# One hybrid transformer layer with three attention branches and gated feed-forward

A Trainium2 kernel in Tile, and a series of changes to it. Each change is traced through the code, then its result is given.

The kernel computes a layer of 512 tokens: memory, MoBA and forgetting attention, each scaled by a tanh gate, an output projection with residual, and a gated feed-forward block. Most matrix products run on TensorE in three passes over hi and lo parts of each operand, accumulating in eight PSUM banks of tags `m` and `a`. All weight matrices but those of the feed-forward block are listed in `pieces`; they are loaded in the order of their due points, split into hi and lo in list order, and handed out by `take` strictly in list order. Nearly all SBUF data lives in 47 slots of tag `u`. `later` counts calls of `run_due`, `beside` queues attention and other side steps to run between matmuls, and dependencies on the tiles supply the semaphore waits.

## The inputs

The reference program's inputs, by name, type and shape:

~~~text
x: float32 [1, 512, 1024]
mem: float32 [1, 256, 1024]
g_mix: float32 [1, 1024]
w_in: float32 [1, 1024, 6664]
b_forget: float32 [1, 8]
g_q_moba: float32 [1, 64]
g_k_moba: float32 [1, 64]
g_q_fox: float32 [1, 64]
g_k_fox: float32 [1, 64]
g_q_mem: float32 [1, 128]
g_k_mem: float32 [1, 128]
g_mem: float32 [1, 1024]
w_mem_kv: float32 [1, 1024, 1024]
w_br_moba: float32 [1, 512, 1024]
w_br_fox: float32 [1, 512, 1024]
w_br_mem: float32 [1, 512, 1024]
w_out: float32 [1, 1024, 1024]
g_ffn: float32 [1, 1024]
w_gate: float32 [1, 1024, 2816]
w_up: float32 [1, 1024, 2816]
w_down: float32 [1, 2816, 1024]
~~~

## The kernel

This version passes the check below. Parts that the changes do not touch are left out, as marked.

~~~python
from collections import deque
from contextlib import ExitStack
import numpy as np
import concourse.bass as bass
import concourse.tile as tile
from concourse import mybir
from concourse._compat import with_exitstack
from concourse.masks import make_identity
F32 = mybir.dt.float32
F32R = mybir.dt.float32r
AF = mybir.ActivationFunctionType
OP = mybir.AluOpType
AX = mybir.AxisListType
P = 128
S = 512
NT = S // P
M = 256
MT = M // P
D = 1024
KD = D // P
DFF = 2816
KF = DFF // P
EPS = 1e-6
BIG = 1e30
SLOT = 1056
NSLOT = 47
Q_M, K_M, V_M, Q_F, K_F, V_F, Q_C, A_M, A_F, A_C = (
    0, 512, 1024, 1536, 2048, 2560, 3080, 3592, 4616, 5640)
PASSES = ((0, 0), (0, 1), (1, 0))
def f32(ap):
    return ap.bitcast(F32)
@with_exitstack
def hybrid_layer(ctx, tc, rope, x, mem, g_mix, w_in, b_forget, g_q_moba, g_k_moba, g_q_fox,
# ... lines 34 to 37 left out
    consts = ctx.enter_context(tc.tile_pool(name="consts", bufs=1))
    U = ctx.enter_context(tc.tile_pool(name="u", bufs=1))
    small = ctx.enter_context(tc.tile_pool(name="small", bufs=6))
    psum = ctx.enter_context(tc.tile_pool(name="psum", bufs=1, space=bass.MemoryType.PSUM))
    dram = ctx.enter_context(tc.tile_pool(name="dram", bufs=1, space=bass.MemoryType.DRAM))
    ctx.enter_context(tc.manual_schedule())
    def slot(name, dt=F32):
        return U.tile([P, SLOT], dt, name=name, tag="u", bufs=NSLOT)
    table = [None]
    def use_table(name):
        if table[0] != name:
            act.preload_act_table_set(name)
            table[0] = name
    halves = {}
    def half_slot(name):
        t = halves.pop(name, None)
        if t is not None:
            return t[:, 512:1024]
        halves[name] = t = slot(name)
        return t[:, :512]
    BANKS = {"m": 3, "a": 5}
    def bank(tag):
        return psum.tile([P, 512], F32, name="ps_" + tag, tag=tag, bufs=BANKS[tag])
    def sm(name, w, bufs=6):
        return small.tile([P, w], F32, name=name, tag=name, bufs=bufs)
    def dsrc(t, offset, pattern):
        return bass.AP(tensor=t.tensor, offset=t.offset + offset, ap=pattern)
    pieces = []
    due = {}
    def cols(w, kh, ncols, col, width):
        return dsrc(w, kh * 4 * P * ncols + col, [[ncols, P], [P * ncols, 4], [1, width]])
    def plan_cols(w, rows, ncols, col, width):
        for kh in range(rows // P // 4):
            pieces.append(("load", cols(w, kh, ncols, col, width), 4, width))
    def plan_unit(col1, col2):
        i = len(pieces)
        a = {(c, kh): cols(w_in, kh, DIN, (col1, col2)[c], 256) for c in range(2) for kh in range(2)}
        pieces.extend([("load", a[0, 0], 4, 256), ("load", a[0, 1], 4, 256),
                       ("pair", (a[1, 0], a[1, 1]), 4, 256), ("sum", (i + 2, i), 4, 256),
                       ("sum", (i + 3, i + 1), 4, 256),
                       ("pair", (a[1, 0], a[0, 0]), 4, 256), ("load", a[1, 1], 4, 256)])
        due.update({i + 2: i - 5, i: i - 4, i + 1: i - 3, i + 5: i - 2, i + 6: i + 3})
    DIN = w_in.shape[2]
    for c in (0, 256):
        plan_cols(w_mem_kv, D, 1024, c, 256)
    for c in (512, 768):
        plan_cols(w_mem_kv, D, 1024, c, 256)
    for c in (0, 256):
        plan_cols(w_in, D, DIN, Q_C + c, 256)
    def plan_gate(a, c):
        plan_cols(w_in, D, DIN, a + 256 * c, 256)
    def plan_branch(wb, c):
        plan_cols(wb, 512, D, 256 * c, 256)
    def plan_gates(a, wb, chunks):
        for c in chunks:
            plan_gate(a, c)
            plan_branch(wb, c)
    for c in (0, 1):
        plan_gate(A_C, c)
    plan_unit(K_M, Q_M)
    plan_unit(V_M, V_M + 256)
    for c in (0, 1):
        plan_branch(w_br_mem, c)
    plan_gates(A_C, w_br_mem, (2,))
    plan_unit(K_M + 256, Q_M + 256)
    plan_gates(A_C, w_br_mem, (3,))
    plan_cols(w_in, D, DIN, V_F + 256, 264)
    plan_cols(w_in, D, DIN, K_F + 256, 256)
    plan_cols(w_in, D, DIN, Q_F + 256, 256)
    plan_gates(A_M, w_br_moba, (0, 1))
    for b in (K_F, Q_F, V_F):
        plan_cols(w_in, D, DIN, b, 256)
    plan_gates(A_M, w_br_moba, (2, 3))
    plan_gates(A_F, w_br_fox, (0, 1, 2, 3))
    for c in range(0, D, 256):
        plan_cols(w_out, D, D, c, 256)
    raws, split, used = {}, {}, {}
    st = {"load": 0, "split": 0, "take": 0, "stage": 0}
    HALVES = 8
    RAW_AHEAD = 3
    loads = sorted((i for i, piece in enumerate(pieces) if piece[0] != "sum"),
                   key=lambda i: due.get(i, i - RAW_AHEAD))
    for piece in pieces:
        if piece[0] == "sum":
            for i in piece[1]:
                used[i] = used.get(i, 0) + 1
    w_lows = deque()
    def load_next():
        i = loads[st["load"]]
        st["load"] += 1
        kind, src, nk, w = pieces[i]
        r = raws[i] = slot("w_raw")
        dst = r[:, :nk * w].rearrange("p (k c) -> p k c", k=nk)
        if kind == "pair":
            nc.sync.dma_start(dst, src[0])
            nc.gpsimd.dma_start(dst, src[1], accum_op=OP.add)
        else:
            nc.sync.dma_start(dst, src)
    def load_due():
        while st["load"] < len(loads):
            i = loads[st["load"]]
            if due.get(i, i - RAW_AHEAD) > st["split"]:
                return
            load_next()
    def drop(i):
        used[i] = used.get(i, 0) - 1
        if used[i] < 0:
            raws.pop(i)
    def split_next(least=0):
        if w_lows:
            w_lows.popleft()()
        i = st["split"]
        if i >= len(pieces) or i >= st["take"] + max(pace["ahead"], least):
            return
        kind, src, nk, w = pieces[i]
        n = nk * w
        if kind == "sum" and i not in raws:
            r = raws[i] = slot("w_sum")
            dve.tensor_tensor(r[:, :n], raws[src[0]][:, :n], raws[src[1]][:, :n], op=OP.add)
            for j in src:
                drop(j)
# ... lines 159 to 166 left out
        act.activation(hi[:, c], r[:, c], AF.Copy)
        def low():
            dve.tensor_tensor(lo[:, c], r[:, c], f32(hi[:, c]), op=OP.subtract)
        if i < HALVES:
# ... lines 171 to 182 left out
    def take(n):
        while st["split"] < st["take"] + n:
            split_next(n)
        while w_lows:
            w_lows.popleft()()
        run_pend()
        got = [split.pop(st["take"] + j) for j in range(n)]
        st["take"] += n
        return got
# ... lines 192 to 194 left out
    QUANTUM = 1300
    pend = []
    def run_pend():
        for fn in pend:
            fn()
        pend.clear()
    def run_due():
        due = [d for d in deferred if d[0] <= 1]
        deferred[:] = [[d[0] - 1, d[1]] for d in deferred if d[0] > 1]
        for d in due:
            d[1]()
    def tick():
# ... lines 207 to 216 left out
        run_pend()
    def mm(ps, lhsT, rhs, n, start, stop):
        if pace["ns"] >= QUANTUM:
            pace["ns"] = 0
            tick()
        pe.matmul(ps, lhsT, rhs, start=start, stop=stop)
        pace["ns"] += n * 0.42
    def flush_side():
# ... lines 225 to 229 left out
        for _ in range(2):
            run_due()
            run_pend()
    def beside(steps, rate):
        side.extend((rate, fn) for fn in steps)
    def later(n, fn):
        deferred.append([n, fn])
    def evac_split(hi, lo, src, scale=None, late=False):
        if scale is None:
            act.activation(hi, src, AF.Copy)
            def low():
                dve.tensor_tensor(lo, src, f32(hi), op=OP.subtract)
        else:
            act.activation(hi, src, AF.Copy, scale=scale)
            def low():
                dve.scalar_tensor_tensor(lo, src, scale, f32(hi), op0=OP.mult, op1=OP.subtract)
        if late:
            pend.append(low)
        else:
            low()
# ... lines 250 to 253 left out
        def by_rows(o, i):
            o3, i3 = (q.rearrange("p (t h) -> p t h", h=nh) for q in (o, i))
            dve.tensor_tensor(o3, i3, rows[:, :, None].to_broadcast([P, w // nh, nh]), op=OP.mult)
# ... lines 257 to 261 left out
        def estimate():
            use_table("natural_log_exp_and_others")
            act.activation(a, v, AF.Ln)
            act.activation(y0, a, AF.Exp, scale=-0.5)
# ... lines 266 to 278 left out
    grow_mem = consts.tile([8, P], F32, name="grow_mem")
    nc.scalar.dma_start(grow_mem, g_mem.rearrange("o (k p) -> (o k) p", p=P))
    mem_h, x_t = [], []
    def load_mem(half):
        r = slot("mem_h")
        v = r[:, :1024].rearrange("p (t d) -> p t d", t=MT)
        nc.sync.dma_start(v, mem[0, :, half * 512:(half + 1) * 512].rearrange("(t p) d -> p t d", p=P))
        mem_h.append(v)
    def load_x():
        r = slot("x_t")
        t = len(x_t)
        nc.sync.dma_start(r[:, :D], x[0, t * P:(t + 1) * P, :])
        x_t.append(r)
# ... lines 292 to 297 left out
    ident = consts.tile([P, P], F32, name="ident")
    make_identity(nc, ident)
    NG = 22
    GMIX, GFFN, GQF, GQM, GQC, GKF, GKM, GKC = 0, 8, 16, 17, 18, 19, 20, 21
    grow = consts.tile([NG, P], F32, name="grow")
# ... lines 303 to 306 left out
    for r, g in ((GQF, g_q_fox), (GQM, g_q_moba), (GKF, g_k_fox), (GKM, g_k_moba)):
        nc.gpsimd.dma_start(grow[r:r + 1].rearrange("o (a d) -> o a d", a=2),
                            dsrc(g, 0, [[64, 1], [0, 2], [1, 64]]))
    nc.gpsimd.dma_start(grow[GQC:GQC + 1], g_q_mem)
    nc.gpsimd.dma_start(grow[GKC:GKC + 1], g_k_mem)
    rope_t = consts.tile([P, NT, 32], F32, name="rope_t")
    nc.gpsimd.dma_start(rope_t, rope)
    grot = consts.tile([P, 2, 16], F32, name="grot")
    nc.gpsimd.dma_start(grot[:, 0], dsrc(g_q_moba, 0, [[0, P], [1, 16]]))
    nc.gpsimd.dma_start(grot[:, 1], dsrc(g_k_moba, 0, [[0, P], [1, 16]]))
    bfor = consts.tile([P, 8], F32, name="bfor")
    nc.gpsimd.dma_start(bfor, dsrc(b_forget, 0, [[0, P], [1, 8]]))
    mz = consts.tile([P, 512], F32, name="mz")
    pool.memset(mz, 0.0)
    pool.affine_select(mz[:, 384:512], mz[:, 384:512], pattern=[[-1, P]], compare_op=OP.is_ge,
                       fill=BIG, base=0, channel_multiplier=1)
    gcol_mem = consts.tile([P, 8], F32, name="gcol_mem")
    gcol = consts.tile([P, NG], F32, name="gcol")
    gneg = consts.tile([P, NG], F32, name="gneg")
    cg = consts.tile([P, 2, NT, 16], F32, name="cg")
    sg = consts.tile([P, 2, NT, 16], F32, name="sg")
    tp = bank("a")
    pe.transpose(tp[:, :8], grow_mem, ident[:8, :8])
    dve.tensor_copy(gcol_mem, tp[:, :8])
    mhT = []
    def turn_mem(half):
        banks = [bank("a"), bank("a")]
        mslots = [slot("mhT", F32R) for _ in range(2)]
        for b in range(2):
            for kk in range(2):
                for t in range(MT):
                    k = 2 * b + kk
                    pe.transpose(banks[b][:, kk * 256 + t * P:kk * 256 + (t + 1) * P],
                                 mem_h[half][:, t, k * P:(k + 1) * P], ident)
        for kk in range(2):
            for b in range(2):
                k = 4 * half + 2 * b + kk
                hi, lo = (mslots[b][:, kk * 512 + o:kk * 512 + o + 256] for o in (0, 256))
                evac_split(hi, lo, banks[b][:, kk * 256:(kk + 1) * 256], gcol_mem[:, k:k + 1])
        for b in range(2):
            for kk in range(2):
                mhT.append(tuple(mslots[b][:, kk * 512 + o:kk * 512 + o + 256] for o in (0, 256)))
    ssp, ssm = sm("ssp", 4, 1), sm("ssm", 2, 1)
    def mem_square(t, half):
        act.activation(half_slot("sqm"), mem_h[half][:, t, :], AF.Square,
                       accum_out=ssp[:, 2 * t + half:2 * t + half + 1])
    def small_gains():
        tg = bank("a")
        pe.transpose(tg[:, :NG], grow, ident[:NG, :NG])
        dve.tensor_copy(gcol, tg[:, :NG])
        for a in (0, 64):
            dve.memset(gcol[a:a + 16, GQM:GQM + 1], 1.0)
            dve.memset(gcol[a:a + 16, GKM:GKM + 1], 1.0)
        dve.tensor_scalar(gcol[:, GQF:GQM + 1], gcol[:, GQF:GQM + 1], -(64.0 ** -0.5), None, op0=OP.mult)
        dve.tensor_scalar(gcol[:, GQC:GQC + 1], gcol[:, GQC:GQC + 1], -(128.0 ** -0.5), None, op0=OP.mult)
        dve.tensor_scalar(gneg, gcol, -1.0, None, op0=OP.mult)
        for j in range(2):
            g = grot[:, j:j + 1, :].to_broadcast([P, NT, 16])
            pool.tensor_tensor(cg[:, j], rope_t[:, :, 0:16], g, op=OP.mult)
            for a in (0, 8):
                g8 = grot[:, j:j + 1, 8 - a:16 - a].to_broadcast([P, NT, 8])
                pool.tensor_tensor(sg[:, j, :, a:a + 8], rope_t[:, :, 16 + a:24 + a], g8, op=OP.mult)
    def tok_group(lhs, t, W, n, tag="m"):
        ps = bank(tag)
        nk = len(lhs)
        for k in range(nk):
            for a, b in PASSES:
                mm(ps[:, :n], lhs[k][a][:, t * P:(t + 1) * P], W[k // 4][b][:, k % 4, :n], n,
                   (k == 0 and (a, b) == PASSES[0]), (k == nk - 1 and (a, b) == PASSES[-1]))
        return ps
    def mem_groups():
        ps = [bank("m"), bank("m")]
        for half in range(2):
            W = take(1)[0]
            for t in range(MT):
                for k in range(4 * half, 4 * half + 4):
                    for a, b in PASSES:
                        mm(ps[t][:, :256], mhT[k][a][:, t * P:(t + 1) * P], W[b][:, k % 4, :], 256,
                           (k == 0 and (a, b) == PASSES[0]), (k == KD - 1 and (a, b) == PASSES[-1]))
        return ps
    def head_chunk(lhs, ntok, d, kind, gc, dst, blk0, lag=9, pre=None, rows=None):
        if lhs is not None:
            W = take(2)
        nh = 256 // d
        raw = slot("raw")
        ss = sm("ss", 16, 4)
        for t in range(ntok):
            ps = tok_group(lhs, t, W, 256) if lhs is not None else pre[t]
            r = raw[:, t * 256:(t + 1) * 256]
            act.activation(r, ps[:, :256], AF.Copy)
            sq = small.tile([P, 256], F32, name="sq", tag="sq", bufs=2)
            act.activation(sq, r, AF.Square)
            pend.append(lambda t=t, sq=sq: dve.tensor_reduce(
                ss[:, t * nh:(t + 1) * nh], sq.rearrange("p (h d) -> p h d", h=nh),
                axis=AX.X, op=OP.add))
        head_rest(raw, ss, ntok, d, kind, gc, dst, blk0, lag, rows=rows)
    def head_rest(raw, ss, ntok, d, kind, gc, dst, blk0, lag, rows=None, e=2, gains=None):
        nh = 256 // d
        w = ntok * nh
        if rows is not None:
            e = lag - 5
        rs = rsqrt(ss[:, :w], 1.0 / d, w, e, rows=rows, nh=nh)
# ... lines 409 to 414 left out
        def rotate():
            j = 0 if gc == GQM else 1
            r4 = raw[:, :ntok * 256].rearrange("p (t h d) -> p t h d", t=ntok, h=nh)
            tmp = small.tile([P, ntok, nh, 16], F32, name="rtmp", tag="rtmp", bufs=2)
# ... lines 419 to 425 left out
        later(e + 3, lambda: norm(0, 2))
        if ntok == NT:
            later(e + 4, lambda: norm(2, 4))
        if kind == "rope":
            later(e + 5, rotate)
        def turn_pair(blk):
            tb = bank("a")
            for tt in range(ntok):
                pe.transpose(tb[:, tt * P:(tt + 1) * P],
                             raw[:, tt * 256 + blk * P:tt * 256 + (blk + 1) * P], ident)
            if gc in (GQM, GQF):
                o = slot("qT", F32R)
                dst[blk0 + blk] = o
                o2 = [(o[:, 0:512], o[:, 0:512]), (o[:, 512:1024], o[:, 512:1024])]
            else:
                ks = [slot("kT", F32R), slot("kT", F32R)]
                dst[blk0 + blk] = ks
                o2 = [(k[:, 0:512], k[:, 512:1024]) for k in ks]
            for h, (hi, lo) in enumerate(o2):
                r = slice(64 * h, 64 * h + 64)
                act.activation(hi[r], tb[r], AF.Copy, scale=g[r])
            for h, (hi, lo) in enumerate(o2):
                r = slice(64 * h, 64 * h + 64)
                q = slice(64 - 64 * h, 128 - 64 * h)
                dve.scalar_tensor_tensor(lo[q if gc in (GQM, GQF) else r], tb[r], g[r],
                                         f32(hi[r]), op0=OP.mult, op1=OP.subtract)
            if gc not in (GQM, GQF):
                def double():
                    nc.gpsimd.dma_start(ks[0][64:128, :1024], ks[0][0:64, :1024])
                    nc.gpsimd.dma_start(ks[1][0:64, :1024], ks[1][64:128, :1024])
                later(1, double)
        def turn(blk):
            if d == 64:
                return turn_pair(blk)
            tb = bank("a")
            w = ntok * P
            for tt in range(ntok):
                pe.transpose(tb[:, tt * P:(tt + 1) * P],
                             raw[:, tt * 256 + blk * P:tt * 256 + (blk + 1) * P], ident)
            o = slot("qkT", F32R)
            evac_split(o[:, :w], o[:, w:2 * w], tb[:, :w], g)
            dst[blk0 + blk] = (o[:, :w], o[:, w:2 * w])
        later(lag, lambda: turn(0))
        later(lag + 1, lambda: turn(1))
    QC, KC, VC = {}, {}, {}
    QM, KM, VM = {}, {}, {}
    QF, KF_, VF = {}, {}, {}
    hT = []
    ssx = sm("ssx", NT, 1)
    def square_x(t):
        act.activation(slot("junk")[:, :D], x_t[t][:, :D], AF.Square, accum_out=ssx[:, t:t + 1])
    def scale_x(t):
        r = rsx[t // 2][:, t % 2:t % 2 + 1]
        e = pool if t < 2 else dve
        e.tensor_scalar(x_t[t][:, :D], x_t[t][:, :D], r, 1.0, op0=OP.mult, op1=OP.mult)
    rsx = {}
    def rms_x(half):
        rsx[half] = rsqrt(ssx[:, 2 * half:2 * half + 2], 1.0 / D, 2, 1)
        later(4, lambda: scale_x(2 * half))
        later(4, lambda: scale_x(2 * half + 1))
# ... lines 486 to 493 left out
    def whole_h(k):
        if k % 2 == 0:
            xf32.append(slot("xf"))
        hi, lo = hT[k]
        dve.tensor_tensor(xf32[-1][:, k % 2 * 512:(k % 2 + 1) * 512], f32(hi), f32(lo), op=OP.add)
    def th_quarter(kh, th, j):
        return xf32[2 * kh + j][:, :1024].rearrange("p (k t) -> p k t", k=2)[
            :, :, th * 256:(th + 1) * 256]
    def th_sum(name, j):
        def part(n):
            return TH[n][:, :1024].rearrange("p (k t) -> p k t", k=4)[:, 2 * j:2 * j + 2]
# ... lines 505 to 541 left out
    RIGHT = {"M1": "B11", "M2": "B21", "M3": "B22", "M4": "T4", "M5": "T1", "M6": "N2", "M7": "T3"}
    LEFT = {"M1": "A11", "M2": "A12", "M3": "S4", "M4": "A22", "M5": "S1", "M6": "S2", "M7": "S3"}
    ORDER = ("M1", "M2", "M5", "M6", "M3", "M7", "M4")
    def tok_unit(done):
        banks, raw = {}, {}
        z = half_slot("zs")
        def after(m):
            if m == "M1":
                act.activation(z, banks.pop(m), AF.Copy)
            elif m == "M2":
                raw[0] = slot("raw")
                add(raw[0][:, 0:512], banks.pop(m), z)
            elif m == "M6":
                add(z, banks.pop(m), z)
                add(raw[0][:, 512:1024], banks["M5"], z)
            elif m == "M3":
                add(raw[0][:, 512:1024], banks.pop(m), raw[0][:, 512:1024])
                done[0](raw[0])
            elif m == "M7":
                add(z, banks.pop(m), z)
                raw[1] = slot("raw")
                add(raw[1][:, 512:1024], banks.pop("M5"), z)
            elif m == "M4":
                add(raw[1][:, 0:512], banks.pop(m), z)
                done[1](raw[1])
        for m in ORDER:
            W = take(1)[0]
            ps = banks[m] = bank("a" if m == "M5" else "m")
            for t2 in range(2):
                for k in range(4):
                    for a, b in PASSES:
                        mm(ps[:, t2 * 256:(t2 + 1) * 256], right_of(RIGHT[m], k, a, t2), W[b][:, k, :],
                           256, (k == 0 and (a, b) == PASSES[0]), (k == 3 and (a, b) == PASSES[-1]))
            later(1, lambda m=m: after(m))
    def add(o, a, b):
        dve.tensor_tensor(o, a, b, op=OP.add)
    def heads_of(kind, gc, dst, blk0, gains=None):
        def done(raw):
            sq = slot("sqh")
            ss = sm("ss", 16, 4)
            later(1, lambda: act.activation(sq[:, :1024], raw[:, :1024], AF.Square))
            later(2, lambda: dve.tensor_reduce(
                ss, sq[:, :1024].rearrange("p (h d) -> p h d", d=64), axis=AX.X, op=OP.add))
            head_rest(raw, ss, NT, 64, kind, gc, dst, blk0, 13, e=3, gains=gains)
        return done
    def values_of(V, pairs):
        def part(raw, p, a, th):
            src = raw[:, th * 512:(th + 1) * 512].rearrange("p (t c) -> p t c", t=2)[
                :, :, a * P:(a + 1) * P].rearrange("p t (s d) -> p t s d", s=2)
            hi, lo = (V[p][:, 2 * th:2 * th + 2, c, :] for c in (slice(0, 4, 3), slice(1, 3)))
            act.activation(hi, src, AF.Copy)
            dve.tensor_tensor(lo, src, f32(hi), op=OP.subtract)
        def done(raw):
            n = 1
            for a, p in enumerate(pairs):
                V[p] = slot("v", F32R)[:, :1024].rearrange("p (j s d) -> p j s d", j=4, s=4)
                for th in range(2):
                    later(n, lambda p=p, a=a, th=th: part(raw, p, a, th))
                    n += 1
        return done
    def idle():
        pass
    rs_mem = sm("rsm", MT, 1)
    def rms_mem():
        dve.tensor_reduce(ssm, ssp.rearrange("p (t a) -> p t a", a=2), axis=AX.X, op=OP.add)
        rsqrt(ssm, 1.0 / D, 2, 1, out=rs_mem)
    def both(f, *args):
        return lambda: [f(*a) for a in args]
    def last_square(t):
        square_x(t)
        rms_x(t // 2)
    beside([both(mem_square, (0, 0), (1, 0)), lambda: square_x(0), lambda: last_square(1),
            both(mem_square, (0, 1), (1, 1)), lambda: square_x(2), lambda: last_square(3),
            rms_mem, small_gains, idle, idle]
           + [both(turn_x, (k,), (k + 1,)) for k in range(0, KD, 2)], 1.0)
    split_next()
    split_next()
    turn_mem(0)
    turn_mem(1)
    for c in range(2):
        pre = mem_groups()
        head_chunk(None, MT, 128, "plain", GKC, KC, 2 * c, lag=22, pre=pre, rows=rs_mem)
    vslots = [slot("memv", F32R) for _ in range(MT)]
    for c in range(2):
        pre = mem_groups()
        for t in range(MT):
            ps = pre[t]
            hi, lo = (vslots[t][:, o + c * 256:o + (c + 1) * 256] for o in (0, 512))
            evac_split(hi, lo, ps[:, :256], rs_mem[:, t:t + 1])
    flush_side()
    sums_of_h(1)
    for c in range(2):
        head_chunk(hT, NT, 128, "plain", GQC, QC, 2 * c)
    YC, YM, YF = {}, {}, {}
    def mem_attention():
# ... lines 637 to 651 left out
        def exps(h, u):
            pt, ps, mn, sume, rc = state["p", h, u]
            for i2 in range(2):
                act.activation(pt[:, i2 * 256:(i2 + 1) * 256], ps[:, i2 * 256:(i2 + 1) * 256], AF.Exp,
                               scale=-1.0, bias=mn[:, i2:i2 + 1], accum_out=sume[:, i2:i2 + 1])
            def scale():
                dve.reciprocal(rc, sume)
                for i2 in range(2):
# ... lines 660 to 663 left out
        def turn(h, u):
            if u == 0:
                state["t", h] = slot("memph", F32R), slot("mempl", F32R)
            pt = state.pop(("p", h, u))[0]
            tb = bank("a")
            for j in range(2):
                for i2 in range(2):
                    pe.transpose(tb[:, j * 256 + i2 * P:j * 256 + (i2 + 1) * P],
                                 pt[:, i2 * 256 + j * P:i2 * 256 + (j + 1) * P], ident)
            hi, lo = (t[:, :1024].rearrange("p (j q) -> p j q", j=2)[:, :, u * 256:(u + 1) * 256]
                      for t in state["t", h])
            evac_split(hi, lo, tb.rearrange("p (j q) -> p j q", j=2), late=True)
        def values(h):
            PT = state.pop(("t", h))
# ... lines 678 to 702 left out
    def attention(pairs, Q, K, V, Y, bias, sign=None):
# ... lines 704 to 733 left out
        def exps(p, s, i):
            nk = (i + 1) * P
            pt, mn, sume, rc = state["p", p, s, i]
            act.activation(pt[:, :nk], pt[:, :nk], AF.Exp, scale=-1.0, bias=mn, accum_out=sume)
            def scale():
                dve.reciprocal(rc, sume)
                pool.tensor_scalar(pt[:, :nk], pt[:, :nk], rc, 1.0, op0=OP.mult, op1=OP.mult)
            later(1, scale)
        def turn(p, s, i):
            half = i // 2
            if i % 2 == 0:
                if half == 0:
                    t = slot("pt0", F32R)[:, :1024].rearrange("p (a j q) -> p a j q", a=2, j=2)
                    state["t", p, s, half] = t[:, 0], t[:, 1]
                else:
                    state["t", p, s, half] = tuple(
                        slot("pt1", F32R)[:, :1024].rearrange("p (j q) -> p j q", j=4)
                        for _ in range(2))
                for t in state["t", p, s, half]:
                    pool.memset(f32(t[:, i + 1, 0:P]), 0.0)
            pt = state.pop(("p", p, s, i))[0]
            tb = bank("a")
            for j in range(i + 1):
                pe.transpose(tb[:, j * P:(j + 1) * P], pt[:, j * P:(j + 1) * P], ident)
            o = (i % 2) * P
            hi, lo = (t[:, :i + 1, o:o + P] for t in state["t", p, s, half])
            evac_split(hi, lo, tb[:, :(i + 1) * P].rearrange("p (j q) -> p j q", q=P), late=True)
        def values(p, s, half):
            PT = state.pop(("t", p, s, half))
# ... lines 763 to 776 left out
                def finish():
                    o = slot("yT", F32R)
                    evac_split(o[:, :512], o[:, 512:1024], y32, sign, late=True)
                    Y[p] = (o[:, :512], o[:, 512:1024])
# ... lines 781 to 784 left out
        LAG = 4
# ... lines 786 to 802 left out
    def v_chunk(V, pairs, n=256, extra=None):
        W = take(2)
# ... lines 805 to 822 left out
    def gate_part(bi, jc):
        W = take(2)
        th = gates[bi, jc] = slot("th")
        for f in range(2):
            ps = bank("m")
            feat_group(W, f, hT, ps)
            use_table("exp_and_others")
            act.activation(th[:, f * 512:(f + 1) * 512], ps, AF.Tanh, scale=0.5)
    def branch_part(bi, Y, jc):
        if bi == 0:
            acc[jc] = slot("acc")
        th = gates.pop((bi, jc))
        W = take(1)
        if any(p not in Y for p in range(4)):
            flush_side()
        rhs = [Y[p] for p in range(4)]
        for f in range(2):
            ps = bank("m")
            feat_group(W, f, rhs, ps)
            t = th[:, f * 512:(f + 1) * 512]
            a = acc[jc][:, f * 512:(f + 1) * 512]
            if bi == 0:
                dve.scalar_tensor_tensor(a, t, 1.0, ps, op0=OP.add, op1=OP.mult)
                continue
            dve.scalar_tensor_tensor(t, t, 1.0, ps, op0=OP.add, op1=OP.mult)
            if bi == 1:
                pool.tensor_tensor(a, a, t, op=OP.add)
                continue
            dve.tensor_tensor(a, a, t, op=OP.add)
            o = slot("mg", F32R)
            hi, lo = o[:, :512], o[:, 512:1024]
            act.activation(hi, a, AF.Copy, scale=0.5)
            dve.scalar_tensor_tensor(lo, a, 0.5, f32(hi), op0=OP.mult, op1=OP.subtract)
            mg[2 * jc + f] = (hi, lo)
    def gate_chunk(bi, Y, jc):
        gate_part(bi, jc)
        branch_part(bi, Y, jc)
    later(11, lambda: beside(mem_attention(), 0.8))
    for jc in (0, 1):
        gate_part(0, jc)
    tok_unit((heads_of("rope", GKM, KM, 0), heads_of("rope", GQM, QM, 0, gneg)))
    tok_unit((values_of(VM, (0, 1)), values_of(VM, (2, 3))))
    later(4, lambda: beside(attention((0, 1), QM, KM, VM, YM, None), 0.75))
    for jc in (0, 1):
        branch_part(0, YC, jc)
    gate_chunk(0, YC, 2)
    tok_unit((heads_of("rope", GKM, KM, 2), heads_of("rope", GQM, QM, 2, gneg)))
    xf32.clear()
    TH.clear()
    right_h.clear()
    later(17, lambda: beside(attention((2, 3), QM, KM, VM, YM, None, -1.0), 0.9))
    gate_chunk(0, YC, 3)
    z = consts.tile([P, NT, 8], F32, name="z")
    bias = {}
    def forget(t, ps):
        dve.tensor_tensor(z[:, t, :], ps[:, 256:264], bfor, op=OP.add)
        if t == NT - 1:
            w = NT * 8
            zf = z.rearrange("p t h -> p (t h)")
            a, e, s, q, r = (small.tile([P, w], F32, name="lf" + str(j), tag="lf" + str(j), bufs=1)
                             for j in range(5))
            def f1():
                act.activation(a, zf, AF.Abs)
                act.activation(e, a, AF.Exp, scale=-1.0)
            def f2():
                dve.tensor_scalar(a, e, 2.0, None, op0=OP.add)
# ... lines 889 to 892 left out
            def f3(ns):
                for n in ns:
                    dve.tensor_tensor(r, r, q, op=OP.mult)
                    dve.tensor_scalar(r, r, 1.0 / n, None, op0=OP.add)
            def f4():
                dve.scalar_tensor_tensor(r, r, 2.0, s, op0=OP.mult, op1=OP.mult)
                dve.scalar_tensor_tensor(r, zf, 0.0, r, op0=OP.min, op1=OP.subtract)
            def cum():
# ... lines 901 to 907 left out
                cd = dram.tile([8, 512], F32, name="cum_d")
# ... lines 909 to 911 left out
            later(2, f2)
            for j, n in enumerate((13, 11, 9, 7, 5, 3, 1)):
                later(3 + j, lambda n=n: f3((n,)))
            later(10, f4)
            later(12, cum)
    state_c = []
    def load_bias(h):
        b = bias[h] = slot("ckb")
        nc.scalar.dma_start(b[:, :512], state_c[0][h:h + 1, :].to_broadcast([P, 512]))
    def mask_bias(h):
        b = bias[h]
        pool.tensor_tensor(b[:, 512:1024].rearrange("p (a k) -> p a k", a=4),
                           b[:, :512].rearrange("p (a k) -> p a k", a=4),
                           mz[:, None, 384:512].to_broadcast([P, 4, P]), op=OP.add)
    v_chunk(VF, (2, 3), 264, forget)
    head_chunk(hT, NT, 64, "plain", GKF, KF_, 2)
    head_chunk(hT, NT, 64, "plain", GQF, QF, 2)
    for h in (4, 5, 6, 7):
        load_bias(h)
    for h in (4, 5, 6, 7):
        later(h, lambda h=h: mask_bias(h))
    later(12, lambda: beside(attention((2, 3), QF, KF_, VF, YF, bias), 0.65))
    for jc in (0, 1):
        gate_chunk(1, YM, jc)
    head_chunk(hT, NT, 64, "plain", GKF, KF_, 0)
    head_chunk(hT, NT, 64, "plain", GQF, QF, 0)
    for h in (0, 1, 2, 3):
        load_bias(h)
    v_chunk(VF, (0, 1))
    for h in (0, 1, 2, 3):
        later(h + 1, lambda h=h: mask_bias(h))
    later(4, lambda: beside(attention((0, 1), QF, KF_, VF, YF, bias), 1.0))
    for jc in (2, 3):
        gate_chunk(1, YM, jc)
    G1, G2, TT, T4 = {}, {}, {}, {}
    TAG = {"M1": "a", "M2": "m", "M5": "a", "M6": "m", "M3": "m", "M7": "a", "M4": "a"}
    NU = DFF // 256
    FIRST = ((0, "M1"), (0, "M2"), (1, "M1"), (1, "M2"), (0, "M3"), (1, "M3"), (0, "M5"), (0, "M6"),
             (1, "M5"), (1, "M6"), (0, "M7"), (1, "M7"), (0, "M4"), (1, "M4"))
    B, L, H, banks, got, Z = {}, {}, {}, {}, {}, {}
    def full(t):
        return t[:, :1024]
    def quarter(t):
        return t[:, :1024].rearrange("p (k t) -> p k t", k=4)
    PLACE = {"S1": (0, 1), "S3": (0, 1), "A11": (0, 0), "A12": (1, 0), "A22": (1, 1)}
    def load_quarters(u, names):
        f0 = 256 * u
        def quarter_of(e, t, kh, fh, **how):
            for g, w in enumerate((w_gate, w_up)):
                e.dma_start(
                    t[:, g * 512:(g + 1) * 512].rearrange("p (k c) -> p k c", k=4),
                    dsrc(w, kh * 512 * DFF + f0 + fh * P, [[DFF, P], [P * DFF, 4], [1, P]]), **how)
        for name in names:
            t = L[u, name] = slot("wq")
            quarter_of(nc.sync, t, *PLACE[name])
        for name, kh, fh in (("S1", 1, 1), ("S3", 0, 0)):
            if name in names:
                quarter_of(nc.gpsimd, L[u, name], kh, fh, accum_op=OP.add)
    def load_unit(u):
        load_quarters(u, ("S1", "S3", "A11", "A12", "A22"))
    def sums(u, name):
        a, b = {"S2": ("S1", "A11"), "S4": ("S2", "A12")}[name]
        t = L[u, name] = slot("ws")
        dve.tensor_tensor(full(t), full(L[u, a]), full(L[u, b]), op=OP.add)
    def split_op(u, m, delay=None):
        r = L[u, LEFT[m]]
        hi, lo = slot("wh", F32R), slot("wl", F32R)
        act.activation(full(hi), full(r), AF.Copy)
        def low():
            dve.tensor_tensor(full(lo), full(r), f32(full(hi)), op=OP.subtract)
        if delay is None:
            pend.append(low)
        else:
            later(delay, low)
        H[u, m] = full(hi), full(lo)
    for jc in range(4):
        if jc == 2:
            load_unit(0)
        if jc == 3:
            later(2, lambda: split_op(0, "M1", 1))
            later(4, lambda: split_op(0, "M2", 1))
            later(6, lambda: sums(0, "S2"))
            later(8, lambda: split_op(0, "M5", 1))
        gate_chunk(2, YF, jc)
    use_table("natural_log_exp_and_others")
    mgl = [mg[j] for j in range(KD)]
    x1 = []
    for t in range(NT):
        r = slot("x1")
        nc.sync.dma_start(r[:, :D], x[0, t * P:(t + 1) * P, :])
        x1.append(r)
    ss2 = consts.tile([P, NT, 4], F32, name="ss2")
    def out_sum(t, c, ps):
        xs = x1[t][:, c * 256:(c + 1) * 256]
        dve.tensor_tensor(xs, ps[:, :256], xs, op=OP.add)
        sq = small.tile([P, 256], F32, name="sq", tag="sq", bufs=2)
        act.activation(sq, xs, AF.Square, accum_out=ss2[:, t, c:c + 1])
    def out_group(t, c, W):
        out_sum(t, c, tok_group(mgl, t, W, 256))
    def out_pair(t, c, W):
        ps = {u: bank("m") for u in (t, t + 1)}
        for ks in (range(KD - 1), (KD - 1,)):
            for u in ps:
                for k in ks:
                    for a, b in PASSES:
                        mm(ps[u][:, :256], mgl[k][a][:, u * P:(u + 1) * P], W[k // 4][b][:, k % 4, :],
                           256, (k == 0 and (a, b) == PASSES[0]),
                           (k == KD - 1 and (a, b) == PASSES[-1]))
        for u in ps:
            out_sum(u, c, ps[u])
    h2, Xf = {}, {}
    x1_d = dram.tile([NT, P, D], F32, name="x1_d")
# ... lines 1024 to 1047 left out
    def right_split(name, x, parts=1, sign=1.0):
        hi, lo = slot("xh", F32R), slot("xl", F32R)
        w = 1024 // parts
        for c in (slice(o, o + w) for o in range(0, 1024, w)):
            act.activation(hi[:, c], x[:, c], AF.Copy, scale=sign)
            if sign == 1.0:
                dve.tensor_tensor(lo[:, c], x[:, c], f32(hi[:, c]), op=OP.subtract)
            else:
                dve.scalar_tensor_tensor(lo[:, c], x[:, c], sign, f32(hi[:, c]), op0=OP.mult,
                                         op1=OP.subtract)
        B[name] = full(hi), full(lo)
    T = {}
    def right_sum(name, a, b, op):
        T[name] = slot("xt")
        dve.tensor_tensor(full(T[name]), full(a), full(b), op=op)
    for c in range(2):
        Ws = take(2)
        if c == 0:
            later(2, lambda: split_op(0, "M4", 1))
            later(4, lambda: sums(0, "S4"))
            later(6, lambda: split_op(0, "M7", 1))
        else:
            load_quarters(1, ("A11", "A12"))
            later(2, lambda: split_op(0, "M6", 1))
            later(5, lambda: split_op(0, "M3", 1))
        for t in range(0, NT, 2):
            out_pair(t, c, Ws)
    W2, W3 = take(2), take(2)
    pace["ahead"] = 0
    for t in range(NT):
        if t == 2:
            load_quarters(1, ("S1", "S3", "A22"))
        out_group(t, 2, W2)
        out_group(t, 3, W3)
        norm2(t)
        if t == 2:
# ... lines 1084 to 1086 left out
    while deferred:
        run_due()
        run_pend()
    use_table("silu_and_others")
    def product(u, m, hooks):
        ps = banks[u, m] = bank(TAG[m])
        w = [a.rearrange("p (g k c) -> p g k c", g=2, k=4) for a in H.pop((u, m))]
        r = [quarter(a) for a in B[RIGHT[m]]]
        n = 0
        hooks = deque(hooks)
        for g in range(2):
            for k in range(4):
# ... lines 1099 to 1137 left out
    def glu(u, j):
        z = Z[u, j][:, :1024].rearrange("p (t g c) -> p t g c", t=2, g=2)
        act.activation(z[:, :, 0, :], z[:, :, 0, :], AF.Silu, scale=1.0 - 2 * j)
    def pairs_of(t, ne=2):
        return t[:, :ne * 512].rearrange("p (e t c) -> p e t c", e=ne, t=2)
    def glu_mul(u, j):
        z = Z.pop((u, j))[:, :1024].rearrange("p (t g c) -> p t g c", t=2, g=2)
        G = (G1, G2)[j]
# ... lines 1146 to 1149 left out
    NPAIR = (NU + 1) // 2
    def units(p):
        return min(2, NU - 2 * p)
# ... lines 1153 to 1164 left out
    DOWN = {"A11": (0, 0), "A12": (0, 1), "A21": (1, 0), "A22": (1, 1)}
# ... lines 1166 to 1183 left out
    def low_down(p, m):
        for fn in lows.pop((p, m)):
            fn()
    def left_down(p, m):
# ... lines 1188 to 1190 left out
        act.activation(hi[:, :w], r[:, :w], AF.Copy)
        def low():
            lo = slot("dl", F32R)
            dve.tensor_tensor(lo[:, :w], r[:, :w], f32(hi[:, :w]), op=OP.subtract)
            HD[p, m] = hi, lo
        lows.setdefault((p, m), []).append(low)
    def right_down(p, m):
# ... lines 1198 to 1209 left out
        act.activation(hi, x, AF.Copy, scale=-1.0 if name == "N2" else 1.0)
        def low():
            if name == "N2":
                dve.scalar_tensor_tensor(lo, x, -1.0, f32(hi), op0=OP.mult, op1=OP.subtract)
# ... lines 1214 to 1217 left out
    TAG_D = {"M1": "aa", "M5": "mm", "M6": "ma", "M2": "aa", "M3": "aa", "M7": "aa", "M4": "aa"}
    def down(p, m, hooks=(), t2s=(0, 1)):
        if p == 0 and 0 in t2s:
            acc_d[m] = [bank(tag) for tag in TAG_D[m]]
# ... lines 1222 to 1239 left out
    def halves_of(t):
        return t[:, :1024].rearrange("p (t d) -> p t d", t=2)
    def x1_quarter(th, dh):
        return x1_d[2 * th:2 * th + 2, :, dh * 512:(dh + 1) * 512].rearrange("t p d -> p t d")
    def store_quarter(z, th, dh, t2=None):
        for t in range(2) if t2 is None else (t2,):
            r = (2 * th + t) * P
            nc.sync.dma_start(out[0, r:r + P, dh * 512:(dh + 1) * 512], halves_of(z)[:, t])
    def residual(z, th, dh):
        nc.gpsimd.dma_start(halves_of(z), x1_quarter(th, dh), accum_op=OP.add)
# ... lines 1250 to 1284 left out
    def finish_down(t2):
        x = zd["x21"]
        dve.tensor_tensor(halves_of(x)[:, t2], halves_of(x)[:, t2], acc_d["M4"][t2], op=OP.subtract)
        store_quarter(x, 0, 1, t2)
    order = list(FIRST) + [(u, m) for u in range(2, NU) for m in ORDER]
    n_up = len(order)
    LAST = 3
# ... lines 1292 to 1360 left out
_INS = ['x', 'mem', 'g_mix', 'w_in', 'b_forget', 'g_q_moba', 'g_k_moba', 'g_q_fox', 'g_k_fox',
        'g_q_mem', 'g_k_mem', 'g_mem', 'w_mem_kv', 'w_br_moba', 'w_br_fox', 'w_br_mem', 'w_out',
        'g_ffn', 'w_gate', 'w_up', 'w_down']
_OUTS = [((1, 512, 1024), 'float32')]
def kernel(**inputs):
# ... lines 1366 to 1371 left out
    args.append(nc.dram_tensor("const_rope", rope.shape, F32, kind="ExternalInput").ap())
    for name in _INS:
        a = np.ascontiguousarray(inputs[name])
        arrays[f"in_{name}_dram"] = a
        args.append(nc.dram_tensor(f"in_{name}_dram", a.shape, mybir.dt.from_np(a.dtype),
                                   kind="ExternalInput").ap())
    for i, (shape, dtype) in enumerate(_OUTS):
        dt = mybir.dt.from_np(np.dtype(dtype))
        args.append(nc.dram_tensor(f"out_{i}_dram", shape, dt, kind="ExternalOutput").ap())
# ... lines 1381 to 1385 left out
~~~

## The check

Each version is built for the chip and then run in the instruction-level simulator with its race detector on. The run must end, and the outputs must be finite and agree with the reference within bounds. A version can fail by a data race (a PSUM bank conflict among them), a semaphore race, a deadlock, NaN or inf, wrong values, a read of memory that it has not written, or a refusal by the build. The simulator fills memory that was never written with NaN and refuses most reads of bytes that still belong to an earlier tile. Tile gives a tile its slot at its first write; tiles of one tag take their slots in the order in which the code first writes them, while other ready work may be reordered; a deadlock over slots is found when the kernel is built.

## Change 1, to the kernel above

~~~diff
--- before.py
+++ after.py
@@ -104,7 +104,10 @@
     plan_cols(w_in, D, DIN, V_F + 256, 264)
     plan_cols(w_in, D, DIN, K_F + 256, 256)
     plan_cols(w_in, D, DIN, Q_F + 256, 256)
-    plan_gates(A_M, w_br_moba, (0, 1))
+    for c in (0, 1):
+        plan_gate(A_M, c)
+    for c in (0, 1):
+        plan_branch(w_br_moba, c)
     for b in (K_F, Q_F, V_F):
         plan_cols(w_in, D, DIN, b, 256)
     plan_gates(A_M, w_br_moba, (2, 3))
~~~

The change plans the weight pieces of the first two A_M gates together, followed by the two matching w_br_moba branches, instead of alternating gate and branch. Two things are to be checked: whether w_raw slots of tag u are freed before later first writes need them, and whether each take made under gate_chunk(1, YM, jc) receives the pieces planned for it.

`plan_cols` makes `rows // P // 4` pieces, so each gate gives two and each branch one: six pieces, all `"load"` of 4 blocks by 256 columns, at the same six indices. `loads` sorts by `due.get(i, i - RAW_AHEAD)`, which looks only at the index, and `load_next` writes one `w_raw` slot per piece. Number, size and order of those slots do not depend on which matrix a piece names.

`take` pops `split` by index from `st["take"]`. The six now lie as gate 0 in two halves, gate 1 in two halves, branch 0, branch 1. `gate_chunk(1, YM, 0)` takes gate 0's two pieces in `gate_part`; then `take(1)` in `branch_part` gets gate 1's first half and multiplies it with YM. `gate_chunk(1, YM, 1)` uses gate 1's second half and branch 0 as its gate, then branch 1.

All six pieces have one shape, so nothing refuses the build. `acc[0]` and `acc[1]` collect wrong products, and `mg` carries them through the projection into the output.

Verdict: it gives wrong values.

Result: the version gave wrong values.

~~~text
output 0 (1, 512, 1024): relative error 1.027e-01 (under 2e-2 is asked for); farthest at (0, 458, 422): 7.865934371948242 for 6.099207401275635
~~~

## Change 2, to the kernel above

~~~diff
--- before.py
+++ after.py
@@ -930,9 +930,11 @@
         load_bias(h)
     for h in (4, 5, 6, 7):
         later(h, lambda h=h: mask_bias(h))
-    later(12, lambda: beside(attention((2, 3), QF, KF_, VF, YF, bias), 0.65))
+    later(15, lambda: beside(attention((2, 3), QF, KF_, VF, YF, bias), 0.7))
     for jc in (0, 1):
-        gate_chunk(1, YM, jc)
+        gate_part(1, jc)
+    for jc in (0, 1):
+        branch_part(1, YM, jc)
     head_chunk(hT, NT, 64, "plain", GKF, KF_, 0)
     head_chunk(hT, NT, 64, "plain", GQF, QF, 0)
     for h in (0, 1, 2, 3):
~~~

The change runs gate_part(1, jc) for both chunks before branch_part(1, YM, jc) for both, and starts the fox attention of pairs (2, 3) at later(15) with rate 0.7. Two things are to be checked: whether the order of take calls matches the order plan_gates(A_M, w_br_moba, (0, 1)) puts in pieces, and whether that attention's steps finish before the slots they read are reused.

`plan_gates(A_M, w_br_moba, (0, 1))` alternates: two pieces of gate 0, one of branch 0, two of gate 1, one of branch 1. `take(n)` pops `split` at `st["take"] + j` and knows nothing of the matrix. The calls now ask for 2, 2, 1, 1. `gate_part(1, 0)` gets gate 0. `gate_part(1, 1)` gets branch 0 and the first half of gate 1. `branch_part(1, YM, 0)` gets the second half of gate 1, and `branch_part(1, YM, 1)` gets branch 1.

So `gates[1, 1]` is a tanh of the wrong product, and `acc[0]` gains YM times gate weights. Each of these six pieces is 4 blocks by 256 columns, so the build accepts it, and after six pieces the order agrees again.

`later(15, ...)` only moves attention steps in the code. A slot of tag `u` passes on when every access of its tile is done, and `branch_part` calls `flush_side()` while YF lacks a pair. Reuse damages nothing; the swapped weights alone make the values wrong.

Verdict: it gives wrong values.

Result: the version gave wrong values.

~~~text
output 0 (1, 512, 1024): relative error 1.022e-01 (under 2e-2 is asked for); farthest at (0, 53, 449): -0.05184638500213623 for 1.8184257745742798
~~~

## Change 3, to the kernel above

~~~diff
--- before.py
+++ after.py
@@ -73,10 +73,11 @@
         i = len(pieces)
         a = {(c, kh): cols(w_in, kh, DIN, (col1, col2)[c], 256) for c in range(2) for kh in range(2)}
         pieces.extend([("load", a[0, 0], 4, 256), ("load", a[0, 1], 4, 256),
-                       ("pair", (a[1, 0], a[1, 1]), 4, 256), ("sum", (i + 2, i), 4, 256),
+                       ("add", (a[1, 0], a[1, 1]), 4, 256),
+                       ("add", (a[0, 0], a[1, 0], a[1, 1]), 4, 256),
                        ("sum", (i + 3, i + 1), 4, 256),
-                       ("pair", (a[1, 0], a[0, 0]), 4, 256), ("load", a[1, 1], 4, 256)])
-        due.update({i + 2: i - 5, i: i - 4, i + 1: i - 3, i + 5: i - 2, i + 6: i + 3})
+                       ("add", (a[1, 0], a[0, 0]), 4, 256), ("load", a[1, 1], 4, 256)])
+        due.update({i + 2: i - 4, i: i - 4, i + 1: i - 3, i + 3: i - 4, i + 5: i - 1, i + 6: i + 3})
     DIN = w_in.shape[2]
     for c in (0, 256):
         plan_cols(w_mem_kv, D, 1024, c, 256)
@@ -128,9 +129,10 @@
         kind, src, nk, w = pieces[i]
         r = raws[i] = slot("w_raw")
         dst = r[:, :nk * w].rearrange("p (k c) -> p k c", k=nk)
-        if kind == "pair":
+        if kind == "add":
             nc.sync.dma_start(dst, src[0])
-            nc.gpsimd.dma_start(dst, src[1], accum_op=OP.add)
+            for more in src[1:]:
+                nc.gpsimd.dma_start(dst, more, accum_op=OP.add)
         else:
             nc.sync.dma_start(dst, src)
     def load_due():
@@ -870,7 +872,7 @@
     xf32.clear()
     TH.clear()
     right_h.clear()
-    later(17, lambda: beside(attention((2, 3), QM, KM, VM, YM, None, -1.0), 0.9))
+    later(19, lambda: beside(attention((2, 3), QM, KM, VM, YM, None, -1.0), 1.0))
     gate_chunk(0, YC, 3)
     z = consts.tile([P, NT, 8], F32, name="z")
     bias = {}
@@ -930,9 +932,11 @@
         load_bias(h)
     for h in (4, 5, 6, 7):
         later(h, lambda h=h: mask_bias(h))
-    later(12, lambda: beside(attention((2, 3), QF, KF_, VF, YF, bias), 0.65))
+    later(15, lambda: beside(attention((2, 3), QF, KF_, VF, YF, bias), 0.7))
     for jc in (0, 1):
-        gate_chunk(1, YM, jc)
+        gate_part(1, jc)
+    for jc in (0, 1):
+        branch_part(1, YM, jc)
     head_chunk(hT, NT, 64, "plain", GKF, KF_, 0)
     head_chunk(hT, NT, 64, "plain", GQF, QF, 0)
     for h in (0, 1, 2, 3):
~~~

The change forms one more sum per plan_unit with accumulating DMAs, chaining two adds, retimes two attention starts, and runs both gate_part(1, jc) calls before both branch_part(1, YM, jc) calls. Two things are to be checked: whether successive accumulating DMAs into one w_raw slot are ordered, and whether each take under gate_part and branch_part receives the pieces that plan_gates(A_M, w_br_moba, (0, 1)) laid down for it.

For an `"add"` piece, `load_next` issues one `nc.sync.dma_start` into `dst`, then a `nc.gpsimd.dma_start` with `accum_op=OP.add` for each entry of `src[1:]`, two for the three-part sum. The Trainium skill's page "DMA: Bandwidth & Descriptors" states that an accumulate reads its destination and writes it later, and that only the earlier DMA's full semaphore count orders the two. All three name the same tile `r`, so each write depends on the one before and waits for that count. The sums are complete.

The plan of the moba weights still alternates: gate 0 in two pieces, branch 0 in one, gate 1 in two, branch 1 in one. The calls take 2, 2, 1, 1 by index. `gate_part(1, 0)` is right, but `gate_part(1, 1)` receives branch 0 with gate 1's first half, and `branch_part(1, YM, 0)` receives gate 1's second half. `branch_part(1, YM, 1)` again gets its own piece.

These six pieces have the same shape, so nothing stops the build. `acc[0]` and `acc[1]` sum wrong products, and the output carries them.

Verdict: it gives wrong values.

Result: the version gave wrong values.

~~~text
output 0 (1, 512, 1024): relative error 1.022e-01 (under 2e-2 is asked for); farthest at (0, 53, 449): -0.05184757709503174 for 1.8184257745742798
~~~
